# A change to a kernel

A Trainium2 kernel in raw Bass. Each change is traced through the code before it is run; then its result is given, and at the end why.

## The inputs

From the reference program:

~~~python
D_MODEL = 1024
BATCH = 1
SEQ = 512
DEPTH = 2
N_A_LAYERS = DEPTH // 2
N_B_LAYERS = DEPTH - N_A_LAYERS
NORM_EPS = 1e-6
RWKV_HEAD = 64
RWKV_HEADS = D_MODEL // RWKV_HEAD
DECAY_LORA = max(32, int(round(1.8 * (D_MODEL ** 0.5) / 32)) * 32)
AAA_LORA = max(32, int(round(1.8 * (D_MODEL ** 0.5) / 32)) * 32)
GATE_LORA = max(32, int(round(0.6 * (D_MODEL ** 0.8) / 32)) * 32)
GN_EPS = RWKV_HEAD * 1e-5
N_SHIFT_MIX = 6
DIL_PATTERNS = ((128, 1), (512, 4), (2048, 16))
N_DIL_GROUPS = len(DIL_PATTERNS)
DIL_HEADS = 8
DIL_HEAD_DIM = 64
Q_WIDTH = N_DIL_GROUPS * DIL_HEADS * DIL_HEAD_DIM
ATTN_OUT_WIDTH = DIL_HEADS * DIL_HEAD_DIM
N_EXPERT_GROUPS = 4
EXPERTS_PER_GROUP = 4
N_EXPERTS = N_EXPERT_GROUPS * EXPERTS_PER_GROUP
TOP_K_INNER = 2
EXPERT_HIDDEN = D_MODEL // 2
kernel_name = "yoco_rwkv7_dilated_hmoe"
~~~

The reference program's inputs, by name, type and shape:

~~~text
x: float32 [1, 512, 1024]
norm_mix_g: float32 [2, 1024]
norm_ffn_g: float32 [2, 1024]
rwkv_mu: float32 [1, 6, 1024]
rwkv_w_r: float32 [1, 1024, 1024]
rwkv_w_k: float32 [1, 1024, 1024]
rwkv_w_v: float32 [1, 1024, 1024]
rwkv_w0: float32 [1, 1024]
rwkv_w1: float32 [1, 1024, 64]
rwkv_w2: float32 [1, 64, 1024]
rwkv_a0: float32 [1, 1024]
rwkv_a1: float32 [1, 1024, 64]
rwkv_a2: float32 [1, 64, 1024]
rwkv_g1: float32 [1, 1024, 160]
rwkv_g2: float32 [1, 160, 1024]
rwkv_k_k: float32 [1, 1024]
rwkv_k_a: float32 [1, 1024]
rwkv_r_k: float32 [1, 16, 64]
rwkv_ln_w: float32 [1, 1024]
rwkv_ln_b: float32 [1, 1024]
rwkv_w_o: float32 [1, 1024, 1024]
kv_norm_g: float32 [1024]
w_kv: float32 [1024, 3072]
attn_w_q: float32 [1, 1024, 1536]
attn_w_o: float32 [1, 512, 1024]
moe_w_grp: float32 [2, 1024, 4]
moe_b_grp: float32 [2, 4]
moe_w_exp: float32 [2, 1024, 16]
moe_b_exp: float32 [2, 16]
moe_w_gate: float32 [2, 16, 1024, 512]
moe_w_up: float32 [2, 16, 1024, 512]
moe_w_down: float32 [2, 16, 512, 1024]
final_norm_g: float32 [1024]
~~~

## The kernel

This version passes the check below. Parts that the changes do not touch are left out, as marked.

~~~python
import concourse.bass as bass
from concourse import mybir
from contextlib import ExitStack
fp32 = mybir.dt.float32
i32 = mybir.dt.int32
fp32r = mybir.dt.float32r
ALU = mybir.AluOpType
ACT = mybir.ActivationFunctionType
AX = mybir.AxisListType
P = 128
T = 512
D = 1024
J = T // P
KT = D // P
HD = 64
H = D // HD
LORA = 64
GLORA = 160
C = 64
NC = T // C
SLAB = 4096
# ... lines 22 to 24 left out
MU, W0, A0, KK_, KA_, RK_, GMIX, GFFN, GKV = 0, 48, 56, 64, 72, 80, 88, 104, 120
class Chain:
    def __init__(self, eng, sem):
        self.eng, self.sem, self.base, self.n = eng, sem, 0, 0
# ... lines 29 to 38 left out
        self.before, self.per = self.base + self.n, per
# ... lines 40 to 52 left out
    def sb(self, name, shape, dt=fp32):
        return self.enter_context(self.nc.sbuf_tensor(self.stage + name, shape, dt))
    def ps(self, name, shape, dt=fp32):
        return self.enter_context(self.nc.psum_tensor(self.stage + name, shape, dt))
    def sem(self, name):
        self.sems.append(self.nc.alloc_semaphore(self.stage + name))
        return self.sems[-1]
def rwkv_project(nc, io, g, rw):
    with Scope(nc, "project") as s:
# ... lines 62 to 64 left out
        ring = [s.sb(f"ring{i}", [P, SLAB]) for i in range(2)]
        lh = s.sb("lora_hidden", [P, 2, T])
        parrow = s.sb("parrow", [P, P])
        ss = s.sb("ss", [P, J])
# ... lines 69 to 72 left out
        xhat = k[:, :, :].rearrange("p a b -> p (a b)").rearrange("p (j d) -> p j d", j=J)
# ... lines 74 to 83 left out
        bank = g["bank"]
        x_in, par_in, lora_g, lora_wa = map(s.sem, ["x_in", "par_in", "lora_g", "lora_wa"])
        slab_in = [s.sem(f"slab_in{i}") for i in range(2)]
        sumsq, rms, rstd_ok, xhat_ok = map(s.sem, ["sumsq", "rms", "rstd_ok", "xhat_ok"])
        par_tr, par_ok, tr, ev_t, xx_ok, zero_ok = map(s.sem, ["par_tr", "par_ok", "tr", "ev_t", "xx_ok", "zero_ok"])
        mixed, unit, ev_act, ev_dve, g_stored, v_stored = map(s.sem, ["mixed", "unit", "ev_act", "ev_dve", "g_stored", "v_stored"])
        order = [("g", 5), ("v", 3), ("w", 1), ("a", 4), ("k", 2), ("r", 0)]
# ... lines 91 to 96 left out
        def evacuated(eng, u):
            eng.wait_ge(ev_act if allk[u] == "A" else ev_dve, allk[:u + 1].count(allk[u]))
        block = s.enter_context(nc.Block())
        @block.sync
        def _(sp):
            sp.dma_start(xtok, io["x"].rearrange("b (j p) d -> p (b j) d", p=P)).then_inc(x_in, 16)
            rows = [(MU, io["rwkv_mu"].rearrange("a m (k c) -> (a m k) c", c=P)), (W0, io["rwkv_w0"].rearrange("a (k c) -> (a k) c", c=P)),
# ... lines 104 to 140 left out
        def _(pe):
# ... lines 142 to 144 left out
            for kt in range(KT):
                if kt == KT - 1:
                    pe.wait_ge(par_ok, 1)
                for j in range(J):
                    last = nc.tensor.transpose(bank[kt][:, P * j:P * j + P], xhat[:, j, P * kt:P * kt + P], g["ident"][:, :])
                last.then_inc(tr, 1)
            seen = set()
            def begin(u):
# ... lines 153 to 157 left out
            for i, (name, mu) in enumerate(order):
# ... lines 159 to 164 left out
                if name == "g":
                    pe.wait_ge(lora_g, 48)
                    for m, (lo, n) in enumerate([(0, P), (P, GLORA - P)]):
                        b = begin(u)
                        for kt in range(KT):
                            mix(kt)
                            last = nc.tensor.matmul(b[0:n, :], g1[:, kt, lo:lo + n], x[:, kt, :], start=kt == 0, stop=kt == KT - 1)
# ... lines 172 to 182 left out
                elif name == "v":
                    for j in range(J):
                        for half in range(2):
# ... lines 186 to 189 left out
                            for kt in range(KT):
                                mix(kt)
                                last = nc.tensor.matmul(b[:, :], x[:, kt, P * j:P * j + P], wv[:, kt, :], start=kt == 0, stop=kt == KT - 1)
                            last.then_inc(unit, 1)
                            u += 1
                elif name in "wa":
# ... lines 196 to 199 left out
                    for kt in range(KT):
                        mix(kt)
                        last = nc.tensor.matmul(b[0:LORA, :], l1[:, kt, :], x[:, kt, :], start=kt == 0, stop=kt == KT - 1)
# ... lines 203 to 210 left out
                else:
                    for m in range(KT):
# ... lines 213 to 217 left out
                        for kt in range(KT):
                            mix(kt)
                            last = nc.tensor.matmul(b[:, :], wm[:, kt, P * (m % 4):P * (m % 4) + P], x[:, kt, :], start=kt == 0, stop=kt == KT - 1)
# ... lines 221 to 276 left out
            nc.vector.tensor_copy(g["par"][:, :], bank[7][:, 0:P]).then_inc(par_ok, 1)
# ... lines 278 to 286 left out
                nc.vector.tensor_scalar(xT[:, kt, 1:T + 1], bank[kt][:, :], g["par"][:, GMIX + kt:GMIX + kt + 1], None, ALU.mult).then_inc(ev_t, 1)
# ... lines 288 to 301 left out
                    nc.vector.scalar_tensor_tensor(out=xm[i % 2][:, kt, :], in0=xx[:, kt, :], scalar=g["par"][:, MU + KT * mu + kt:MU + KT * mu + kt + 1],
                                                   in1=xT[:, kt, 1:T + 1], op0=ALU.mult, op1=ALU.add).then_inc(mixed, 1)
# ... lines 304 to 306 left out
def rwkv_operands(nc, io, g, rw):
    with Scope(nc, "operands") as s:
# ... lines 309 to 312 left out
        bank = g["bank"]
        small, n_ok, sq_ok, sum_ok, root_ok, cs_ok, ex_ok = map(s.sem, ["small", "n_ok", "sq_ok", "sum_ok", "root_ok", "cs_ok", "ex_ok"])
        rcp, nn_ok, rate_ok, k_ok, rk_ok, bonus_mm, order, exp_ok = map(s.sem, ["rcp", "nn_ok", "rate_ok", "k_ok", "rk_ok", "bonus_mm", "dve_order", "exp_ok"])
        block = s.enter_context(nc.Block())
        @block.vector
        def _(dve):
            ch = Chain(dve, order)
            par = g["par"]
# ... lines 321 to 350 left out
            for m in range(KT):
                dve.wait_ge(nn_ok, m + 1)
                last = nc.vector.scalar_tensor_tensor(out=a[:, m, :], in0=n[:, m, :], scalar=-1.0, in1=a[:, m, :], op0=ALU.mult, op1=ALU.mult)
# ... lines 354 to 373 left out
        def _(pe):
# ... lines 375 to 379 left out
            for m in range(KT):
                pe.wait_ge(rk_ok, m + 1)
                for j in range(J):
                    last = nc.tensor.matmul(bank[0][:, H * j + 2 * m:H * j + 2 * m + 2], tmp[:, m, j:T:J], hsel[:, m, :], start=True, stop=True)
            last.then_inc(bonus_mm, 1)
def rwkv_chunks(nc, io, g, rw):
    PAIRS, GP = H // 2, 4
    with Scope(nc, "chunks") as s:
# ... lines 388 to 394 left out
        be = s.sb("be", [P, PAIRS, 2, C])
# ... lines 396 to 400 left out
        bank = g["bank"]
        names = ["ar_ok", "bk_ok", "bks_ok", "lh_ok", "mm_done", "n_done", "t_done", "tm_ok", "me_ok", "ne_ok", "te_ok", "q_ok", "nq_done", "nt_done", "td_ok", "nd_ok",
                 "nq_ev", "nt_ev", "o1_done", "z_ev", "yp_ev", "fe_done", "fe_ev_d", "fe_ev_a", "o2_done", "so_ev", "dec_ok", "v_in", "y_st"]
        sem = {x: s.sem(x) for x in names}
        setup, zeroed, turn = s.sem("setup"), s.sem("zeroed"), s.sem("turn")
        heads = lambda b: slice(b, H, 2)
        half = lambda b: slice(C * b, C * b + C)
# ... lines 408 to 419 left out
        def _(sp):
            for x in ["v_in", "y_st"]:
                sp.sem_inc(sem[x], 1)
            with sp.Fori(0, NC) as c:
                wait = waiter(sp, c)
                wait("o2_done", 2, 0)
                src = io["v_dram"][bass.ds(c * C, C), :]
# ... lines 427 to 432 left out
        def _(pool):
# ... lines 434 to 439 left out
            with pool.Fori(0, NC) as c:
# ... lines 441 to 444 left out
                at = bass.ds(c * C, C)
# ... lines 446 to 473 left out
        def _(act):
# ... lines 475 to 477 left out
            with act.Fori(0, NC) as c:
                wait = waiter(act, c)
                for b in range(2):
                    wait("t_done", 2, b + 1)
                    src = bank[6 + b][:, :].rearrange("p (m r k) -> p m r k", m=GP, r=2)
# ... lines 483 to 491 left out
                for lv in range(5):
                    for gr in range(2):
                        wait("nt_done", 10, 2 * lv + gr + 1)
                        src = bank[4 + gr][:, 0:GP * C].rearrange("p (h t) -> p h t", h=GP)
# ... lines 496 to 506 left out
        def _(dve):
# ... lines 508 to 513 left out
            with dve.Fori(0, NC) as c:
# ... lines 515 to 523 left out
                for lv in range(6):
                    for gr in range(2):
                        wait("nq_done", 12, 2 * lv + gr + 1)
                        b = bank[6 + gr][:, :].rearrange("p (h x t) -> p h x t", h=GP, x=2)
                        at = pairs(gr)
# ... lines 529 to 563 left out
        def _(pe):
# ... lines 565 to 570 left out
            with pe.Fori(0, NC) as c:
# ... lines 572 to 582 left out
                for q in QUARTERS:
                    for place in range(GP * q, GP * q + GP):
                        h, par = head(place)
# ... lines 586 to 590 left out
                for place in range(H):
                    h, par = head(place)
# ... lines 593 to 641 left out
def rwkv_finish(nc, io, g, rw):
    h = g["h"]
    with Scope(nc, "finish") as s:
        big = lambda x: rw[x][:, :, :].rearrange("p a b -> p (a b)").rearrange("p (j d) -> p j d", j=J)
        y, v, gate, sq, zT = big("r"), big("k"), big("w"), big("a"), rw["n"]
        ring = [rw[x][:, :, :] for x in ["e1", "e2"]]
# ... lines 648 to 650 left out
        bank = g["bank"]
        y_in, vg_in, h_in, wo_in, order, mu_ok, cent_ok, sq_ok, var_ok, root_ok = map(
            s.sem, ["y_in", "vg_in", "h_in", "wo_in", "order", "mu_ok", "cent_ok", "sq_ok", "var_ok", "root_ok"])
        rstd_ok, normed, z_ok, tr, ev_a, ev_d, o_done, h_ok, pool_order, ln_in = map(
            s.sem, ["rstd_ok", "normed", "z_ok", "tr", "ev_a", "ev_d", "o_done", "h_ok", "pool_order", "ln_in"])
# ... lines 656 to 670 left out
        def _(dve):
# ... lines 672 to 682 left out
            for j in range(J):
# ... lines 684 to 686 left out
                nc.vector.reciprocal(var[:, j, :], var[:, j, :]).then_inc(rstd_ok, 1)
# ... lines 688 to 692 left out
            for kt in range(1, KT, 2):
                dve.wait_ge(tr, kt + 1)
                nc.vector.tensor_copy(zT[:, kt, :], bank[kt][:, :]).then_inc(ev_d, 1)
            dve.wait_ge(h_in, 16)
            for u in range(2 * J):
                dve.wait_ge(o_done, u + 1)
                hh = h[:, u // 2, 512 * (u % 2):512 * (u % 2) + 512]
                nc.vector.tensor_tensor(hh, bank[u][:, :], hh, ALU.add).then_inc(h_ok, 1)
        @block.gpsimd
        def _(pool):
            ch = Chain(pool, pool_order)
            pool.wait_ge(ln_in, 32)
            for j in range(J):
                pool.wait_ge(rstd_ok, j + 1)
# ... lines 707 to 710 left out
        def _(act):
            for j in range(J):
                act.wait_ge(cent_ok, j + 1)
                nc.scalar.activation(sq[:, j, :], y[:, j, :], ACT.Square).then_inc(sq_ok, 1)
            for j in range(J):
                act.wait_ge(var_ok, j + 1)
                nc.scalar.activation(var[:, j, :], var[:, j, :], ACT.Sqrt, scale=1.0 / HD, bias=g["eps"][:, 1:2]).then_inc(root_ok, 1)
            for kt in range(0, KT, 2):
                act.wait_ge(tr, kt + 1)
                nc.scalar.activation(zT[:, kt, :], bank[kt][:, :], ACT.Copy).then_inc(ev_a, 1)
        @block.tensor
        def _(pe):
            pe.wait_ge(z_ok, J)
            for kt in range(KT):
                for j in range(J):
                    last = nc.tensor.transpose(bank[kt][:, P * j:P * j + P], y[:, j, P * kt:P * kt + P], g["ident"][:, :])
                last.then_inc(tr, 1)
            pe.wait_ge(ev_a, KT // 2)
            pe.wait_ge(ev_d, KT // 2)
            pe.wait_ge(wo_in, 32)
            for u in range(2 * J):
                for kt in range(KT):
                    last = nc.tensor.matmul(bank[u][:, :], zT[:, kt, P * (u // 2):P * (u // 2) + P], ring[u % 2][:, kt, :], start=kt == 0, stop=kt == KT - 1)
                last.then_inc(o_done, 1)
def moe(nc, io, g, layer):
    h, bank = g["h"], g["bank"]
    NE, NG, EG = 16, 4, 4
    FH = D // 2
    SPLITS = 4
    PIECE = 2048
    with Scope(nc, f"moe{layer}") as s:
# ... lines 742 to 744 left out
        raw = [s.sb(f"raw{i}", [P, PIECE]) for i in range(6)]
        whi = [s.sb(f"whi{i}", [P, PIECE], fp32r) for i in range(SPLITS)]
        wlo = [s.sb(f"wlo{i}", [P, PIECE], fp32r) for i in range(SPLITS)]
        xg = s.sb("xg", [P, D])
        xhi = [s.sb(f"xhi{i}", [P, KT, P], fp32r) for i in range(2)]
        xlo = [s.sb(f"xlo{i}", [P, KT, P], fp32r) for i in range(2)]
# ... lines 751 to 757 left out
        ss, rstd = s.sb("ss", [P, J]), s.sb("rstd", [P, J])
# ... lines 759 to 774 left out
        par_in, sumsq, rms, rstd_ok, xhat_ok, xn_ok, xn_st, tr, ev_a, ev_d, lg_done, order = map(
            s.sem, ["par_in", "sumsq", "rms", "rstd_ok", "xhat_ok", "xn_ok", "xn_st", "tr", "ev_a", "ev_d", "lg_done", "order"])
        gs_ok, eg_ok, d_ok, e2_ok, ms_ok, rank_done, pos_ok, tok_zero, tok_st, tok_in, tok_tr, idx_ok, zero_ok = map(
            s.sem, ["gs_ok", "eg_ok", "d_ok", "e2_ok", "ms_ok", "rank_done", "pos_ok", "tok_zero", "tok_st", "tok_in", "tok_tr", "idx_ok", "zero_ok"])
        comb_in = [s.sem(f"comb_in{i}") for i in range(J)]
        comb_ok, turn = s.sem("comb_ok"), s.sem("turn")
        def loop_sems(tag):
            r = {x: s.sem(tag + x) for x in ["hi_ok", "split_ok", "piece_used", "xt_done", "xh_ok", "xl_ok", "sg_ok", "hid_ok", "ht_done", "hh_ok", "hl_ok",
# ... lines 783 to 790 left out
        def start(eng, m, names):
            for x in names:
                eng.sem_inc(m[x], {"split_ok": 6, "piece_used": m["lead"]}.get(x, 1))
# ... lines 794 to 799 left out
        def split_hi(act, m, n, slot, uses):
            act.wait_ge(m["raw_in"][slot % 6], uses * 16)
            act.wait_ge(m["piece_used"], n + 1)
            nc.scalar.activation(whi[slot % SPLITS][:, :], raw[slot % 6][:, :], ACT.Copy).then_inc(m["hi_ok"], 1)
        def split_lo(dve, m, n, slot):
            dve.wait_ge(m["hi_ok"], n + 2)
            nc.vector.tensor_tensor(wlo[slot % SPLITS][:, :], raw[slot % 6][:, :], whi[slot % SPLITS][:, :].bitcast(fp32), ALU.subtract).then_inc(m["split_ok"], 1)
        def product(pe, m, n, slot, b, hi, lo, k0, begin, end):
# ... lines 808 to 813 left out
            ins.then_inc(m["piece_used"], 1)
        def pe_tokens(pe, m, c):
            pe.wait_ge(m["xg_in"], c * 16 + 16)
            pe.wait_ge(m["xl_ok"], c * 2 + 1)
# ... lines 818 to 826 left out
        def pe_gate(pe, m, c, x, half, n, slot):
            if half == 0:
                pe.wait_ge(m["xl_ok"], c * 2 + 3)
# ... lines 830 to 840 left out
        def act_tokens(act, m, c, x):
            act.wait_ge(m["xt_done"], c + 2)
            for b in range(2):
                nc.scalar.activation(xhi[x][:, 4 * b:4 * b + 4, :], bank[b][:, :].rearrange("p (k t) -> p k t", k=4), ACT.Copy).then_inc(m["xh_ok"], 1)
        def dve_tokens(dve, m, c, x):
            for b in range(2):
                dve.wait_ge(m["xh_ok"], c * 2 + b + 2)
                nc.vector.tensor_tensor(xlo[x][:, 4 * b:4 * b + 4, :], bank[b][:, :].rearrange("p (k t) -> p k t", k=4),
                                        xhi[x][:, 4 * b:4 * b + 4, :].bitcast(fp32), ALU.subtract).then_inc(m["xl_ok"], 1)
        def act_gate(act, m, c, n):
            act.wait_ge(m["piece_used"], n + m["lead"] + 1)
            act.wait_ge(m["hid_ok"], c + 1)
            nc.scalar.activation(sg[:, :], bank[2][:, :], ACT.Silu).then_inc(m["sg_ok"], 1)
        def dve_up(dve, m, c, n):
            dve.wait_ge(m["piece_used"], n + m["lead"] + 1)
# ... lines 856 to 858 left out
        def act_hidden(act, m, c):
            act.wait_ge(m["ht_done"], c + 2)
            nc.scalar.activation(hhi[:, :, :], bank[4][:, :].rearrange("p (k t) -> p k t", k=4), ACT.Copy).then_inc(m["hh_ok"], 1)
        def dve_hidden(dve, m, c):
            dve.wait_ge(m["hh_ok"], c + 2)
            nc.vector.tensor_tensor(hlo[:, :, :], bank[4][:, :].rearrange("p (k t) -> p k t", k=4), hhi[:, :, :].bitcast(fp32),
                                    ALU.subtract).then_inc(m["hl_ok"], 1)
        def act_output(act, m, c, half, n):
            act.wait_ge(m["piece_used"], n + m["lead"] + 1)
            if half == 0:
                act.wait_ge(m["y_st"], c * 16 + 1)
            nc.scalar.activation(yo[:, 512 * half:512 * half + 512], bank[5 + half][:, :], ACT.Copy).then_inc(m["y_ok"], 1)
# ... lines 871 to 919 left out
        def _(pool):
# ... lines 921 to 946 left out
            def outputs(rows):
                for j in range(J):
                    for k in range(2):
                        dst = (xn if k == 0 else xnT2)[:, j, :]
                        pool.indirect_dma_start(dst, None, rows, bass.IndirectOffsetOnAxis(ap=pos[:, k, j:j + 1], axis=0)).then_inc(comb_in[j], 16)
# ... lines 952 to 958 left out
        def _(act):
            start(act, main, ["hi_ok", "xh_ok", "sg_ok", "hh_ok", "y_ok", "y_st"])
            for j in range(J):
                nc.scalar.activation(yo[:, :], h[:, j, :], ACT.Square, accum_out=ss[:, j:j + 1]).then_inc(sumsq, 1)
                act.wait_ge(sumsq, j + 1)
            nc.scalar.activation(ss[:, :], ss[:, :], ACT.Sqrt, scale=1.0 / D, bias=g["eps"][:, 0:1]).then_inc(rms, 1)
            act.wait_ge(xn_ok, J)
            act.dma_start(xn_dram.rearrange("(p j) d -> p j d", j=J), xn[:, :, :]).then_inc(xn_st, 16)
            for kt in range(0, KT, 2):
                act.wait_ge(tr, kt + 1)
                nc.scalar.activation(xnT[:, kt, :], bank[kt][:, :], ACT.Copy).then_inc(ev_a, 1)
            act.wait_ge(gs_ok, 1)
            nc.scalar.activation(v16[0][:, :, :], v16[0][:, :, :], ACT.Exp).then_inc(eg_ok, 1)
            act.wait_ge(d_ok, 1)
# ... lines 973 to 977 left out
            def round_(e, x):
                first, last = (isinstance(e, int) and e == v for v in (0, NE - 1))
# ... lines 980 to 1015 left out
        def _(dve):
            start(dve, main, ["split_ok", "xl_ok", "hid_ok", "hl_ok"])
            dve.wait_ge(rms, 1)
            nc.vector.reciprocal(rstd[:, :], ss[:, :]).then_inc(rstd_ok, 1)
            dve.wait_ge(rstd_ok, 1)
# ... lines 1021 to 1023 left out
            for kt in range(1, KT, 2):
                dve.wait_ge(tr, kt + 1)
                nc.vector.tensor_copy(xnT[:, kt, :], bank[kt][:, :]).then_inc(ev_d, 1)
# ... lines 1027 to 1038 left out
            V.tensor_tensor(v16[0][:, :, :], gl, over(gm), ALU.subtract).then_inc(gs_ok, 1)
# ... lines 1040 to 1054 left out
            V.tensor_tensor(dd[:, :], m2[:, :], m1[:, :], ALU.subtract).then_inc(d_ok, 1)
# ... lines 1056 to 1090 left out
            def round_(e, x):
                first, last = (isinstance(e, int) and e == v for v in (0, NE - 1))
                todo = ([] if first else [piece(e, x, k) for k in (4, 5)]) + [piece(e + 1, 1 - x, k) for k in range(2 if last else 4)]
                lo = lambda: split_lo(dve, main, *todo.pop(0)[:2])
# ... lines 1095 to 1099 left out
                if not last:
# ... lines 1101 to 1107 left out
            with overflow(dve):
                start(dve, more, ["split_ok", "xl_ok", "hid_ok", "hl_ok"])
                def further_round(e, b, c):
                    dve_tokens(dve, more, c, 0)
                    for k in range(6):
                        split_lo(dve, more, c * 6 + k, k)
# ... lines 1114 to 1116 left out
            for j in range(J):
                dve.wait_ge(comb_in[j], 32)
                for k in range(2):
                    src = (xn if k == 0 else xnT2)[:, j, :]
                    V.scalar_tensor_tensor(out=h[:, j, :], in0=src, scalar=wgt[:, k, j:j + 1], in1=h[:, j, :], op0=ALU.mult, op1=ALU.add).then_inc(comb_ok, 1)
                    dve.wait_ge(comb_ok, 2 * j + k + 1)
        @block.tensor
        def _(pe):
            start(pe, main, ["piece_used", "xt_done", "ht_done"])
            pe.wait_ge(xn_ok, J)
            for kt in range(KT):
                for j in range(J):
                    last = nc.tensor.transpose(bank[kt][:, P * j:P * j + P], xn[:, j, P * kt:P * kt + P], g["ident"][:, :])
                last.then_inc(tr, 1)
            pe.wait_ge(ev_a, KT // 2)
            pe.wait_ge(ev_d, KT // 2)
            pe.wait_ge(par_in, 80)
            for j in range(J):
                for kt in range(KT):
                    last = nc.tensor.matmul(bank[0][:, (NG + NE) * j:(NG + NE) * (j + 1)], xnT[:, kt, P * j:P * j + P], wr[:, kt, :], start=kt == 0, stop=kt == KT - 1)
            last.then_inc(lg_done, 1)
# ... lines 1138 to 1144 left out
            def round_(e, x):
                first, last = (isinstance(e, int) and e == v for v in (0, NE - 1))
                k = iter(range(6))
                at = lambda: piece(e, x, next(k))[:2]
                pe_gate(pe, main, e, x, 0, *at())
                if not first:
                    pe_hidden(pe, main, e - 1)
                pe_gate(pe, main, e, x, 1, *at())
                if not first:
                    for half in range(2):
                        pe_down(pe, main, e - 1, half, *at())
                if not last:
                    pe_tokens(pe, main, e + 1)
                for half in range(2):
                    pe_up(pe, main, e, x, half, *at())
# ... lines 1160 to 1163 left out
            with overflow(pe):
                start(pe, more, ["piece_used", "xt_done", "ht_done"])
                pe.wait_ge(main["y_ok"], 2 * NE + 1)
                def further_round(e, b, c):
                    pe_tokens(pe, more, c)
                    for k, part in enumerate([pe_gate, pe_up]):
# ... lines 1170 to 1173 left out
                        pe_down(pe, more, c, half, c * 6 + (4 + half), 4 + half)
                each_further(pe, further_round)
def attention(nc, io, g):
    h, bank = g["h"], g["bank"]
    G, AH = 3, 8
    W = AH * HD
    SCALE = HD ** -0.5
# ... lines 1181 to 1195 stand in the diff
        negm = s.sb("negm", [P, G, J, AH])
# ... lines 1197 to 1212 stand in the diff
        def projected(u):
            gi, kind, i = u // 12, u % 12 // 4, u % 4
# ... lines 1215 to 1230 stand in the diff
            ch.inc(nc.gpsimd.memset(mask[0][:, :, :], 0.0))
            ch.inc(nc.gpsimd.memset(mask[1][:, :], 0.0))
            ch.inc(nc.gpsimd.memset(mask[2][:, :], 1.0))
            ch.link(nc.gpsimd.memset(residue[:, :], 0.0))
            def keep(m, op, fill, base, pattern, per_partition):
                ch.link(nc.gpsimd.affine_select(out=m, in_=m, compare_op=op, fill=fill, base=base, pattern=pattern, channel_multiplier=per_partition))
            m0 = mask[0][:, :, :].rearrange("p j (i k) -> p j i k", i=J)
            window = P
            keep(m0, ALU.is_ge, FAR, 0, [[1, J], [-1, J], [-J, P]], J)
            keep(m0, ALU.is_ge, FAR, window, [[-1, J], [1, J], [J, P]], -J)
            keep(mask[1][:, :], ALU.is_ge, FAR, 0, [[-1, P]], 1)
            keep(mask[2][:, :], ALU.is_ge, 0.0, 0, [[-1, P]], 1)
            r4 = residue[:, :].rearrange("p (a b) -> p a b", b=4)
            nc.gpsimd.affine_select(out=r4, in_=r4, compare_op=ALU.not_equal, fill=1.0, base=0, pattern=[[0, P // 4], [-1, 4]],
                                    channel_multiplier=1).then_inc(mask_ok, 1)
# ... lines 1246 to 1261 stand in the diff
                    act.wait_ge(o_done, u - 1)
                nc.scalar.activation(pT[u % 2], bank[3 + u % 2][:, :], ACT.Copy).then_inc(pt_ok, 1)
            for u, (gi, hh, js) in enumerate(units):
                act.wait_ge(max_ok, u + 1)
                if u >= 2:
                    act.wait_ge(t_done, u - 1)
                n = T // len(js)
                for i, j in enumerate(js):
                    ins = nc.scalar.activation(pr[u % 2][:, n * i:n * i + n], sm[u % 2][:, n * i:n * i + n], ACT.Exp,
                                               bias=negm[:, gi, j, hh:hh + 1], accum_out=lsum[:, gi, j, hh:hh + 1])
# ... lines 1272 to 1283 stand in the diff
            dve.wait_ge(rms, 1)
            V.reciprocal(rstd[:, :], ss[:, :]).then_inc(rstd_ok, 1)
# ... lines 1286 to 1297 stand in the diff
            ch.link(V.tensor_scalar(mask[2][:, :], mask[2][:, :], 1.0, -FAR, ALU.subtract, ALU.mult))
            def output(u):
                gi, hh, js = units[u]
                dve.wait_ge(o_done, u + 1)
                src = bank[5 + u % 2][:, 0:HD * len(js)].rearrange("p (j v) -> p j v", j=len(js))
                V.tensor_copy(oacc[gi][:, js[0]:js[0] + len(js), HD * hh:HD * hh + HD], src).then_inc(o_ev, 1)
            dve.wait_ge(ev_a, NPROJ // 2)
            for u, (gi, hh, js) in enumerate(units):
# ... lines 1306 to 1308 left out
                if gi == 0:
                    V.scalar_tensor_tensor(out=sm[u % 2], in0=bank[u % 3][:, :], scalar=SCALE, in1=mask[0][:, js[0], :], op0=ALU.mult, op1=ALU.add).then_inc(sm_ok, 1)
                    dve.wait_ge(sm_ok, u + 1)
                    V.tensor_reduce(out=negm[:, gi, js[0], hh:hh + 1], in_=sm[u % 2], axis=AX.X, op=ALU.max, negate=True).then_inc(max_ok, 1)
                else:
                    v3 = lambda x: x.rearrange("p (j t) -> p j t", j=J)
                    V.scalar_tensor_tensor(out=v3(sm[u % 2]), in0=v3(bank[u % 3][:, :]), scalar=SCALE,
                                           in1=mask[gi][:, :].rearrange("p (x t) -> p x t", x=1).to_broadcast([P, J, P]), op0=ALU.mult, op1=ALU.add).then_inc(sm_ok, 1)
                    dve.wait_ge(sm_ok, u + 1)
# ... lines 1318 to 1323 stand in the diff
            dve.wait_ge(max_ok, NU)
            ch.link(V.tensor_tensor(least[:, :, :], negm[:, 0, :, :], negm[:, 1, :, :], ALU.min))
            ch.link(V.tensor_tensor(least[:, :, :], least[:, :, :], negm[:, 2, :, :], ALU.min))
            for gi in range(G):
                ins = V.tensor_tensor(negm[:, gi, :, :], negm[:, gi, :, :], least[:, :, :], ALU.subtract)
                if gi < G - 1:
                    ch.inc(ins)
                else:
                    ch.wait()
                    ins.then_inc(d_ok, 1)
            dve.wait_ge(e_ok, 1)
            for gi in range(G):
                ch.link(V.tensor_tensor(lsum[:, gi, :, :], lsum[:, gi, :, :], negm[:, gi, :, :], ALU.mult))
# ... lines 1337 to 1339 left out
            for gi in range(G):
                ch.link(V.tensor_tensor(negm[:, gi, :, :], negm[:, gi, :, :], den[:, :, :], ALU.mult))
            dve.wait_ge(o_ev, NU)
            heads = lambda t, j: t[:, j, :].rearrange("p (h v) -> p h v", h=AH)
            for j in range(J):
                for gi in range(G):
                    ch.link(V.tensor_tensor(heads(oacc[gi], j), heads(oacc[gi], j),
# ... lines 1347 to 1358 stand in the diff
            pe.wait_ge(xhat_ok, J)
            for kt in range(KT):
# ... lines 1361 to 1381 stand in the diff
            nc.tensor.matmul(bank[7][:, 0:P], residue[:, :], residue[:, :], start=True, stop=True).then_inc(res_mm, 1)
            def scores(u):
                gi, hh, js = units[u]
                rows = slice(HD * (hh % 2), HD * (hh % 2) + HD)
                if u >= 3:
                    pe.wait_ge(sm_ok, u - 2)
                for i, j in enumerate(js):
                    q = qT[gi][rows, hh // 2, P * j:P * j + P]
                    out, k = (bank[u % 3][:, :], kT[gi][rows, hh // 2, :]) if gi == 0 else (bank[u % 3][:, P * i:P * i + P], kT[gi][rows, hh // 2, P * j:P * j + P])
                    ins = nc.tensor.matmul(out, q, k, start=True, stop=True)
                ins.then_inc(s_done, 1)
            def values(u):
                gi, hh, js = units[u]
# ... lines 1395 to 1397 left out
                for i in range(J):
                    out = bank[5 + u % 2][:, 0:HD] if gi == 0 else bank[5 + u % 2][:, HD * i:HD * i + HD]
                    ins = nc.tensor.matmul(out, pT[u % 2][:, P * i:P * i + P], vv[gi][:, i, HD * hh:HD * hh + HD],
                                           start=gi > 0 or i == 0, stop=gi > 0 or i == J - 1)
# ... lines 1402 to 1404 left out
            for u in range(NU):
# ... lines 1406 to 1410 left out
                for i in range(J):
                    ins = nc.tensor.transpose(bank[3 + u % 2][:, P * i:P * i + P], pr[u % 2][:, P * i:P * i + P], g["ident"][:, :])
                ins.then_inc(t_done, 1)
                if u >= 1:
                    values(u - 1)
            values(NU - 1)
            pe.wait_ge(comb_ok, J)
            for b in range(W // P):
# ... lines 1419 to 1432 stand in the diff
    with Scope(nc, "final") as s:
        gb = s.sb("gb", [P, D])
        junk = s.sb("junk", [P, D])
        ss, rstd = s.sb("ss", [P, J]), s.sb("rstd", [P, J])
        g_in, sumsq, rms, rstd_ok, done, stored = map(s.sem, ["g_in", "sumsq", "rms", "rstd_ok", "done", "stored"])
        block = s.enter_context(nc.Block())
# ... lines 1439 to 1446 left out
        def _(act):
            for j in range(J):
                nc.scalar.activation(junk[:, :], h[:, j, :], ACT.Square, accum_out=ss[:, j:j + 1]).then_inc(sumsq, 1)
                act.wait_ge(sumsq, j + 1)
            nc.scalar.activation(ss[:, :], ss[:, :], ACT.Sqrt, scale=1.0 / D, bias=g["eps"][:, 0:1]).then_inc(rms, 1)
        @block.vector
        def _(dve):
            dve.wait_ge(rms, 1)
            nc.vector.reciprocal(rstd[:, :], ss[:, :]).then_inc(rstd_ok, 1)
            dve.wait_ge(rstd_ok, 1)
# ... lines 1457 to 1460 left out
def build(nc, io, out):
    top = Scope(nc, "all")
    with top:
        g = {
            "ident": top.sb("ident", [P, P]), "par": top.sb("par", [P, P]), "eps": top.sb("eps", [P, 2]),
            "blockones": top.sb("blockones", [P, P]), "chmask": top.sb("chmask", [P, P]), "upper": top.sb("upper", [P, P]), "ones": top.sb("ones", [P, P]), "h": top.sb("h", [P, J, D]),
            "ident2": top.sb("ident2", [P, C]), "down4": top.sb("down4", [P, 4]), "base16": top.sb("base16", [P, 16]), "tokid": top.sb("tokid", [P, J]), "ints": top.sb("ints", [P, 16], i32), "lowmask": top.sb("lowmask", [C, C]), "bonus": top.sb("bonus", [P, J, H]),
            "bank": [top.ps(f"bank{i}", [P, 512]) for i in range(8)],
            "ready": top.sem("constants_ready"),
        }
        io["g_dram"] = nc.dram_tensor("g_dram", [T, D], fp32).ap()
        for i in range(2):
            io[f"xn_dram{i}"] = nc.dram_tensor(f"xn_dram{i}", [T, D], fp32).ap()
            io[f"tok_dram{i}"] = nc.dram_tensor(f"tok_dram{i}", [16 * T, 1], fp32).ap()
            io[f"out_dram{i}"] = nc.dram_tensor(f"out_dram{i}", [16 * T, D], fp32).ap()
        io["y_dram"] = nc.dram_tensor("y_dram", [T, D], fp32).ap()
        io["v_dram"] = nc.dram_tensor("v_dram", [T, D], fp32).ap()
        with nc.Block() as block:
            @block.gpsimd
            def _(pool):
# ... lines 1481 to 1496 left out
                for rows, base in ((P, C), (C, 0)):
                    for x in range(2):
                        keep(g["chmask"][0:rows, C * x:C * x + C], 0.0, ALU.is_ge, base - 1 + x, 1, -1)
# ... lines 1500 to 1503 left out
        with Scope(nc, "rwkv") as s:
            rw = {n: s.sb("rw_" + n, [P, KT, T]) for n in "rkwa"}
            rwkv_project(nc, io, g, rw)
            for x in ["n", "e1", "e2", "tmp"]:
                rw[x] = s.sb("rw_" + x, [P, KT, T])
# ... lines 1509 to 1539 left out
    arrays, io = {}, {}
# ... lines 1541 to 1543 left out
        io[name] = nc.dram_tensor(f"in_{name}_dram", a.shape, _mybir.dt.from_np(a.dtype), kind="ExternalInput").ap()
# ... lines 1545 to 1548 left out
~~~

## The check

Each version is built for the chip and then run in the instruction-level simulator with its race detector on. The run must end, and the outputs must be finite and agree with the reference within bounds. A version can fail by a data race, a semaphore race, a deadlock, NaN or inf, wrong values, a read of memory that it has not written, or a refusal by the build. The simulator fills memory that was never written with NaN and refuses most reads of bytes that still belong to an earlier tile.

## Change 1, to the kernel above

~~~diff
--- before.py
+++ after.py
@@ -1181,15 +1181,16 @@
     FAR = -1.0e30
     with Scope(nc, "attn") as s:
         xhat = s.sb("xhat", [P, J, D])
-        xk = s.sb("xk", [P, KT, T])
-        xq = s.sb("xq", [P, KT, T])
-        ring = [s.sb(f"ring{i}", [P, KT, W]) for i in range(3)]
+        whi = [s.sb(f"whi{i}", [P, 4, W], fp32r) for i in range(2)]
+        wlo = [s.sb(f"wlo{i}", [P, 4, W], fp32r) for i in range(2)]
         kT = [s.sb(f"kT{i}", [P, AH // 2, T]) for i in range(G)]
         qT = [s.sb(f"qT{i}", [P, AH // 2, T]) for i in range(G)]
         vv = [s.sb(f"v{i}", [P, J, W]) for i in range(G)]
-        sm, pr, pT = ([xhat[:, n, 512 * i:512 * i + 512] for i in range(2)] for n in range(3))
-        oacc = [xk[:, 0:4, :], xk[:, 4:8, :], xq[:, 0:4, :]]
-        oT = xq[:, 4:8, :]
+        sm, pr = ([xhat[:, n, 512 * i:512 * i + 512] for i in range(2)] for n in range(2))
+        pTb = s.sb("pT", [P, 2, T])
+        pT = [pTb[:, i, :] for i in range(2)]
+        ol = s.sb("ol", [P, W // P, T], fp32r)
+        raw = [xhat[:, 2 * i:2 * i + 2, :].rearrange("p a b -> p (a b)").rearrange("p (k n) -> p k n", k=4) for i in range(2)]
         mask = [s.sb("mask0", [P, J, T]), s.sb("mask1", [P, P]), s.sb("mask2", [P, P])]
         residue = s.sb("residue", [P, P])
         ss, rstd = s.sb("ss", [P, J]), s.sb("rstd", [P, J])
@@ -1197,16 +1198,51 @@
         lsum = s.sb("lsum", [P, G, J, AH])
         least = s.sb("least", [P, J, AH])
         den = s.sb("den", [P, J, AH])
-        sumsq, rms, rstd_ok, xhat_ok, tr, xk_ok, xq_ok, unit, ev_a, ev_d = map(
-            s.sem, ["sumsq", "rms", "rstd_ok", "xhat_ok", "tr", "xk_ok", "xq_ok", "unit", "ev_a", "ev_d"])
+        sumsq, rms, rstd_ok, xhat_ok, tr, xh_ok, xl_ok, unit, ev_a, ev_d = map(
+            s.sem, ["sumsq", "rms", "rstd_ok", "xhat_ok", "tr", "xh_ok", "xl_ok", "unit", "ev_a", "ev_d"])
         pool_order, mask_ok, res_mm, m2_ok, s_done, sm_ok, max_ok, p_ok, t_done, pt_ok, o_done, o_ev = map(
             s.sem, ["pool_order", "mask_ok", "res_mm", "m2_ok", "s_done", "sm_ok", "max_ok", "p_ok", "t_done", "pt_ok", "o_done", "o_ev"])
-        order, d_ok, e_ok, w_ok, comb_ok, otr, ot_a, ot_d, out_done, h_ok = map(
-            s.sem, ["order", "d_ok", "e_ok", "w_ok", "comb_ok", "otr", "ot_a", "ot_d", "out_done", "h_ok"])
-        slab_in = [s.sem(f"slab_in{i}") for i in range(3)]
+        order, d_ok, e_ok, w_ok, comb_ok, otr, out_done, h_ok = map(
+            s.sem, ["order", "d_ok", "e_ok", "w_ok", "comb_ok", "otr", "out_done", "h_ok"])
+        piece_in = [s.sem(f"piece_in{i}") for i in range(2)]
+        hi_ok, lo_ok, piece_used, oh_ok, ol_ok = map(s.sem, ["hi_ok", "lo_ok", "piece_used", "oh_ok", "ol_ok"])
         units = [(0, hh, (j,)) for hh in range(AH) for j in range(J)] + [(gi, hh, tuple(range(J))) for gi in (1, 2) for hh in range(AH)]
         NU = len(units)
         NPROJ = 12 * G
+        pieces = [(gi, kind, kh) for gi in range(G) for kind in range(3) for kh in range(2)]
+        NP = len(pieces)
+        def source(n):
+            if n >= NP:
+                return io["attn_w_o"][0][:, W * (n - NP):W * (n - NP) + W]
+            gi, kind, kh = pieces[n]
+            rows = slice(P * 4 * kh, P * 4 * kh + P * 4)
+            return (io["w_kv"][rows, W * gi:W * gi + W], io["attn_w_q"][0, rows, W * gi:W * gi + W], io["w_kv"][rows, W * (G + gi):W * (G + gi) + W])[kind]
+        def raw_of(n):
+            return vv[1 + n][:, :, :] if n < 2 else raw[n % 2]
+        def gain(n, k):
+            gi, kind, kh = pieces[n]
+            at = (GMIX + KT if kind == 1 else GKV) + 4 * kh + k
+            return g["par"][:, at:at + 1]
+        def split_hi(act, n):
+            act.wait_ge(piece_in[n % 2], 16 * (n // 2 + 1))
+            if n >= 2:
+                if n % 2:
+                    act.wait_ge(unit, 4 * ((n - 3) // 2 + 1))
+                else:
+                    act.wait_ge(piece_used, n // 2)
+            for k in range(4):
+                ins = nc.scalar.activation(whi[n % 2][:, k, :], raw_of(n)[:, k, :], ACT.Copy, scale=gain(n, k) if n < NP else 1.0)
+            ins.then_inc(hi_ok, 1)
+        def split_lo(dve, n):
+            dve.wait_ge(hi_ok, n + 1)
+            for k in range(4):
+                ins = nc.vector.scalar_tensor_tensor(out=wlo[n % 2][:, k, :], in0=raw_of(n)[:, k, :], scalar=gain(n, k) if n < NP else 1.0,
+                                                     in1=whi[n % 2][:, k, :].bitcast(fp32), op0=ALU.mult, op1=ALU.subtract)
+            ins.then_inc(lo_ok, 1)
+        with nc.sbuf_tensor("attn_xhi", [P, KT, T], fp32r) as xhi, nc.sbuf_tensor("attn_xlo", [P, KT, T], fp32r) as xlo:
+            pass
+        oacc = [s.sb(f"oacc{i}", [P, J, W]) for i in range(G)]
+        oh = s.sb("oh", [P, W // P, T], fp32r)
         block = s.enter_context(nc.Block())
         def evacuated(eng, u):
             eng.wait_ge(ev_d if u % 2 else ev_a, u // 2 + 1)
@@ -1215,16 +1251,12 @@
             return (kT, qT, vv)[kind][gi][:, i, :]
         @block.sync
         def _(sp):
-            def load(i, src, k, need):
-                if need:
-                    sp.wait_ge(unit, need)
-                sp.dma_start(ring[i][:, :, :] if k == KT else ring[i][:, :, :].rearrange("p a b -> p (a b)").rearrange("p (a b) -> p a b", a=k),
-                             src.rearrange("(k p) n -> p k n", p=P)).then_inc(slab_in[i], 16)
-            for gi in range(G):
-                for i, src in enumerate([io["w_kv"][:, W * gi:W * gi + W], io["attn_w_q"][0, :, W * gi:W * gi + W],
-                                         io["w_kv"][:, W * (G + gi):W * (G + gi) + W]]):
-                    load(i, src, KT, 12 * (gi - 1) + 4 * (i + 1) if gi else 0)
-            load(0, io["attn_w_o"][0], W // P, 12 * (G - 1) + 4)
+            for n in range(NP + 2):
+                if n in (2, 3):
+                    sp.wait_ge(tr, KT)
+                if n >= 4:
+                    sp.wait_ge(lo_ok, n - 1)
+                sp.dma_start(raw_of(n), source(n).rearrange("(k p) n -> p k n", p=P)).then_inc(piece_in[n % 2], 16)
         @block.gpsimd
         def _(pool):
             ch = Chain(pool, pool_order)
@@ -1246,16 +1278,21 @@
         @block.scalar
         def _(act):
             for j in range(J):
-                nc.scalar.activation(xq[:, 0:2, :].rearrange("p a b -> p (a b)"), h[:, j, :], ACT.Square, accum_out=ss[:, j:j + 1]).then_inc(sumsq, 1)
+                nc.scalar.activation(kT[0][:, 0:2, :].rearrange("p a b -> p (a b)"), h[:, j, :], ACT.Square, accum_out=ss[:, j:j + 1]).then_inc(sumsq, 1)
                 act.wait_ge(sumsq, j + 1)
             nc.scalar.activation(ss[:, :], ss[:, :], ACT.Sqrt, scale=1.0 / D, bias=g["eps"][:, 0:1]).then_inc(rms, 1)
+            split_hi(act, 0)
+            split_hi(act, 1)
             for kt in range(KT):
                 act.wait_ge(tr, kt + 1)
-                act.wait_ge(xk_ok, kt + 1)
-                nc.scalar.activation(xq[:, kt, :], bank[kt][:, :], ACT.Copy, scale=g["par"][:, GMIX + KT + kt:GMIX + KT + kt + 1]).then_inc(xq_ok, 1)
-            for u in range(0, NPROJ, 2):
-                act.wait_ge(unit, u + 1)
-                nc.scalar.activation(projected(u), bank[u % 8][:, :], ACT.Copy).then_inc(ev_a, 1)
+                nc.scalar.activation(xhi[:, kt, :], bank[kt][:, :], ACT.Copy).then_inc(xh_ok, 1)
+            for sl in range(NPROJ // 4):
+                split_hi(act, 2 * sl + 2)
+                for u in (4 * sl, 4 * sl + 2):
+                    act.wait_ge(unit, u + 1)
+                    nc.scalar.activation(projected(u), bank[u % 8][:, :], ACT.Copy).then_inc(ev_a, 1)
+                if sl < NPROJ // 4 - 1:
+                    split_hi(act, 2 * sl + 3)
             def transposed(u):
                 act.wait_ge(t_done, u + 1)
                 if u >= 2:
@@ -1272,12 +1309,14 @@
                 ins.then_inc(p_ok, 1)
                 if u >= 1:
                     transposed(u - 1)
+                if u == 2:
+                    split_hi(act, NP + 1)
             transposed(NU - 1)
             act.wait_ge(d_ok, 1)
             nc.scalar.activation(negm[:, :, :, :], negm[:, :, :, :], ACT.Exp, scale=-1.0).then_inc(e_ok, 1)
-            for b in range(0, 4, 2):
+            for b in range(4):
                 act.wait_ge(otr, b + 1)
-                nc.scalar.activation(oT[:, b, :], bank[b][:, :], ACT.Copy).then_inc(ot_a, 1)
+                nc.scalar.activation(oh[:, b, :], bank[b][:, :], ACT.Copy).then_inc(oh_ok, 1)
         @block.vector
         def _(dve):
             V = nc.vector
@@ -1286,12 +1325,18 @@
             dve.wait_ge(rstd_ok, 1)
             for j in range(J):
                 V.tensor_scalar(xhat[:, j, :], h[:, j, :], rstd[:, j:j + 1], None, ALU.mult).then_inc(xhat_ok, 1)
+            split_lo(dve, 0)
+            split_lo(dve, 1)
             for kt in range(KT):
-                dve.wait_ge(tr, kt + 1)
-                V.tensor_scalar(xk[:, kt, :], bank[kt][:, :], g["par"][:, GKV + kt:GKV + kt + 1], None, ALU.mult).then_inc(xk_ok, 1)
-            for u in range(1, NPROJ, 2):
-                dve.wait_ge(unit, u + 1)
-                V.tensor_copy(projected(u), bank[u % 8][:, :]).then_inc(ev_d, 1)
+                dve.wait_ge(xh_ok, kt + 1)
+                V.tensor_tensor(xlo[:, kt, :], bank[kt][:, :], xhi[:, kt, :].bitcast(fp32), ALU.subtract).then_inc(xl_ok, 1)
+            for sl in range(NPROJ // 4):
+                split_lo(dve, 2 * sl + 2)
+                for u in (4 * sl + 1, 4 * sl + 3):
+                    dve.wait_ge(unit, u + 1)
+                    V.tensor_copy(projected(u), bank[u % 8][:, :]).then_inc(ev_d, 1)
+                if sl < NPROJ // 4 - 1:
+                    split_lo(dve, 2 * sl + 3)
             ch = Chain(dve, order)
             dve.wait_ge(res_mm, 1)
             ch.link(V.tensor_tensor(mask[2][:, :], bank[7][:, 0:P], mask[2][:, :], ALU.mult))
@@ -1318,6 +1363,8 @@
                     V.tensor_reduce(out=negm[:, gi, :, hh], in_=v3(sm[u % 2]), axis=AX.X, op=ALU.max, negate=True).then_inc(max_ok, 1)
                 if u >= 2:
                     output(u - 2)
+                if u == 2:
+                    split_lo(dve, NP + 1)
             output(NU - 2)
             output(NU - 1)
             dve.wait_ge(p_ok, NU)
@@ -1347,12 +1394,12 @@
                                             negm[:, gi, j, :].rearrange("p (h x) -> p h x", x=1).to_broadcast([P, AH, HD]), ALU.mult))
                 ch.link(V.tensor_tensor(oacc[0][:, j, :], oacc[0][:, j, :], oacc[1][:, j, :], ALU.add))
                 V.tensor_tensor(oacc[0][:, j, :], oacc[0][:, j, :], oacc[2][:, j, :], ALU.add).then_inc(comb_ok, 1)
-            for b in range(1, 4, 2):
-                dve.wait_ge(otr, b + 1)
-                V.tensor_copy(oT[:, b, :], bank[b][:, :]).then_inc(ot_d, 1)
+            for b in range(4):
+                dve.wait_ge(oh_ok, b + 1)
+                V.tensor_tensor(ol[:, b, :], bank[b][:, :], oh[:, b, :].bitcast(fp32), ALU.subtract).then_inc(ol_ok, 1)
             for u in range(2 * J):
                 dve.wait_ge(out_done, u + 1)
-                hh = h[:, u // 2, 512 * (u % 2):512 * (u % 2) + 512]
+                hh = h[:, u % J, 512 * (u // J):512 * (u // J) + 512]
                 V.tensor_tensor(hh, bank[u][:, :], hh, ALU.add).then_inc(h_ok, 1)
         @block.tensor
         def _(pe):
@@ -1361,21 +1408,28 @@
                 for j in range(J):
                     last = nc.tensor.transpose(bank[kt][:, P * j:P * j + P], xhat[:, j, P * kt:P * kt + P], g["ident"][:, :])
                 last.then_inc(tr, 1)
-            for u in range(NPROJ):
-                gi, kind, i = u // 12, u % 12 // 4, u % 4
-                b = bank[u % 8]
-                if u >= 8:
-                    evacuated(pe, u - 8)
-                else:
-                    pe.wait_ge(xq_ok, KT)
-                if i == 0:
-                    pe.wait_ge(slab_in[kind], 16 * (gi + 1))
-                x = xq if kind == 1 else xk
-                for kt in range(KT):
-                    w = ring[kind][:, kt, :]
-                    a, c = (x[:, kt, P * i:P * i + P], w) if kind == 2 else (w[:, P * i:P * i + P], x[:, kt, :])
-                    last = nc.tensor.matmul(b[:, :], a, c, start=kt == 0, stop=kt == KT - 1)
-                last.then_inc(unit, 1)
+            def three_passes(out, a, b, begin, end):
+                nc.tensor.matmul(out, a[0], b[0], start=begin, stop=False)
+                nc.tensor.matmul(out, a[0], b[1], start=False, stop=False)
+                return nc.tensor.matmul(out, a[1], b[0], start=False, stop=end)
+            for n, (gi, kind, kh) in enumerate(pieces):
+                pe.wait_ge(lo_ok, n + 1)
+                for i in range(4):
+                    u = n // 2 * 4 + i
+                    if kh == 0:
+                        if u >= 8:
+                            evacuated(pe, u - 8)
+                        elif u == 0:
+                            pe.wait_ge(xl_ok, KT)
+                    for k in range(4):
+                        x = [v[:, 4 * kh + k, P * i:P * i + P] if kind == 2 else v[:, 4 * kh + k, :] for v in (xhi, xlo)]
+                        w = [v[n % 2][:, k, :] if kind == 2 else v[n % 2][:, k, P * i:P * i + P] for v in (whi, wlo)]
+                        a, c = (x, w) if kind == 2 else (w, x)
+                        last = three_passes(bank[u % 8][:, :], a, c, kh == 0 and k == 0, kh == 1 and k == 3)
+                    if kh == 1:
+                        last.then_inc(unit, 1)
+                    elif i == 3:
+                        last.then_inc(piece_used, 1)
             pe.wait_ge(mask_ok, 1)
             pe.wait_ge(ev_a, NPROJ // 2)
             pe.wait_ge(ev_d, NPROJ // 2)
@@ -1419,14 +1473,13 @@
                 for j in range(J):
                     ins = nc.tensor.transpose(bank[b][:, P * j:P * j + P], oacc[0][:, j, P * b:P * b + P], g["ident"][:, :])
                 ins.then_inc(otr, 1)
-            pe.wait_ge(ot_a, 2)
-            pe.wait_ge(ot_d, 2)
-            pe.wait_ge(slab_in[0], 16 * (G + 1))
-            wo = ring[0][:, :, :].rearrange("p a b -> p (a b)").rearrange("p (a b) -> p a b", a=W // P)
+            pe.wait_ge(oh_ok, W // P)
+            pe.wait_ge(ol_ok, W // P)
+            pe.wait_ge(lo_ok, NP + 2)
             for u in range(2 * J):
+                half, j = u // J, u % J
                 for kt in range(W // P):
-                    ins = nc.tensor.matmul(bank[u][:, :], oT[:, kt, P * (u // 2):P * (u // 2) + P], wo[:, kt, 512 * (u % 2):512 * (u % 2) + 512],
-                                           start=kt == 0, stop=kt == W // P - 1)
+                    ins = three_passes(bank[u][:, :], [v[:, kt, P * j:P * j + P] for v in (oh, ol)], [v[half][:, kt, :] for v in (whi, wlo)], kt == 0, kt == W // P - 1)
                 ins.then_inc(out_done, 1)
 def final_norm(nc, io, g, out):
     h = g["h"]
~~~

### Trace

1. The hunks in order:
- Allocation: `xk`, `xq` and `ring` go. New are `whi`/`wlo` (2 x 8 KiB each, fp32r), `pTb` (4 KiB), `ol` (8 KiB) and `raw`, a view of `xhat`. `sm`/`pr` stay in `xhat` rows 0 and 1.
- Semaphores and helpers: `slab_in` becomes `piece_in[0..1]`. `hi_ok`, `lo_ok`, `piece_used`, `oh_ok` and `ol_ok` appear, with `source`, `raw_of`, `gain`, `split_hi` and `split_lo`. `xhi`/`xlo` are allocated and released, then `oacc` and `oh` are allocated.
- SP: 20 loads of [128,4,512].
- ACT: square scratch moves to `kT[0]`; it writes `xhi`, `whi` and `oh`.
- DVE: writes `xlo`, `wlo` and `ol`; the order of the `h` tiles changes.
- PE: three fp32r passes, 18 pieces, units over banks 0 to 7, then the output product.

2. Space. Out go 16+16+48 = 80 KiB. In come 32 (`whi`/`wlo`), 4, 8 and one 32 KiB region shared by `xhi`/`xlo` and `oacc`/`oh`: 76 KiB. The total shrinks by 4 KiB, so space closes.

3. Does the shared region collide? `xhi` and `xlo` are 16 KiB each; `oacc` takes 24 and `oh` 8. The first `oacc` write is `output(0)` on DVE, after DVE has passed `wait_ge(unit, 36)` for u=35. `unit` 36 comes from the last PE matmul of piece 17, the last reader of `xhi`/`xlo`. `oh` is written after `otr`, later still. Each name is written before it is read: `xhi` by ACT, `xlo` by DVE, and PE waits `xl_ok` 8, which is transitive over `xh_ok`. No read under one name follows a write under the other.

4. Does `xhat` reuse collide? Loads 2 and 3 overwrite `xhat` after `sp.wait_ge(tr, KT)`, so all transposes have read it. Load n>=4 waits `lo_ok` n-1, meaning split_lo(n-2) is finished, and that one waited `hi_ok` n-1, so both readers of the slot are done: n=4 waits 3, n=10 waits 9, n=19 waits 18. Piece 18 occupies rows 0 and 1, where `sm` and `pr` lie. DVE's split_lo(18) (sl=8) waits `hi_ok` 19 and precedes every `sm` write; ACT's `pr` write waits `max_ok`, later on DVE. Piece 19 occupies rows 2 and 3, free now that `pT` has moved. Closed.

5. Pieces 0 and 1 land in `vv[1]`, `vv[2]`. Their first other writers are units 20 and 32 upward, which need PE past `lo_ok` 2. Closed.

6. Weight slots. `whi[n%2]` for even n needs piece n-2 (kh=0) consumed: `piece_used` n//2. n=2 waits 1, given after piece 0; n=10 waits 5, piece 8; n=18 waits 9, piece 16. For odd n: n=3 waits `unit` 4, n=9 waits 16, n=19 waits 36, matching pieces 1, 7 and 17. `wlo` follows through `hi_ok`. Closed.

7. Could the loop deadlock? At sl=0 ACT needs load 2 and `piece_used` 1. PE piece 0 needs `lo_ok` 1 and `xl_ok` 8, which DVE gives before split_lo(2). Piece 1 needs `lo_ok` 2, already given. Units 1..4 follow, then split_hi(3) has `unit` 4. At sl=4 split_hi(10) needs piece 8, whose `lo_ok` 9 was given at sl=3, and piece 9's `lo_ok` 10 came from the trailing split at sl=3. At sl=8, pieces 16 and 17 are split; piece 19 is taken at u==2 by both engines. No cycle.

8. PSUM. Each u has its own bank: start at kh=0,k=0 in the first pass, stop at kh=1,k=3 in the last. Four groups are open in four different banks, so the zero-region rule of the Trainium skill (PSUM) is not hit. For u>=8, `evacuated(pe, u-8)` guards the bank at kh=0; u=0 waits `xl_ok` 8, after all eight transposed banks are read.

9. Values. `gain` picks GMIX+KT for q and GKV otherwise, indexed 4*kh+k, which matches weight row tile 4*kh+k. The lo part is raw*gain-hi. Dropping lo*lo is a small error. Output: u//J is the column half, u%J the token tile, in both PE and DVE; `whi[0]` holds piece 18 (columns 0:512), `whi[1]` piece 19. PE waits `lo_ok` 20. Agreed.

10. Operands. ACT and DVE write fp32r to SBUF; PE reads fp32r for both sides, as `moe` sets up. DVE takes one PSUM input in `xlo` and `ol`. Subtractions read fp32 through bitcast. No illegal operand is visible.

11. Semaphore `piece_in[0]`: it receives 16 from each of loads 0, 2, 4 and so on. ACT waits `16 * (n // 2 + 1)`: 16 for n=0, 32 for n=2. Is load 0 always complete, and ACT past the wait for 16, before load 2 can increment? Load 2 is held only by `tr` >= 8. The chain to that is: ACT `rms`, DVE `rstd_ok`, DVE `xhat_ok` 4, PE transposes into eight separate banks, `tr` 8. No PE transpose waits for ACT's copy of an earlier bank. DVE issues the `xhat` writes before split_lo(0), and ACT incremented `rms` before split_hi(0). Nothing in that chain waits for `piece_in` or `hi_ok`.

12. So SP may issue load 2 while load 0 is in flight and ACT still stands at `wait_ge(piece_in[0], 16)`. Does the shared SP queue order them? The Trainium skill (DMA: Bandwidth & Descriptors) says that a DMA counts 16 separate engine completions, that completion is not FIFO per issuing engine, and that two DMAs in flight on one semaphore can satisfy the earlier wait with a mixture. ACT could then read part of `vv[1]` before it lands. The same holds for loads 1 and 3 on `piece_in[1]`.

13. Are later loads exposed too? Load 4 waits `lo_ok` 3, which needs `hi_ok` 3, hence ACT past `piece_in[0]` >= 32. Load 5 waits `lo_ok` 4, hence past `piece_in[1]` >= 32. From n=4 on each semaphore has one load in flight. Only 2 and 3 lack the link. The old ring held reloads by `unit`, which PE gives only after passing the `slab_in` wait, so this is new.

14. Timing makes the overlap unlikely: loads 0 and 1 start with the block while four squares and four scalings pass first. A detector that follows ordering rather than times still sees an increment unordered with the wait for 16. The final order and values would otherwise hold. The forecast is a semaphore race on `piece_in[0]` between load 2's increment and `split_hi(act, 0)`; the remaining doubt is whether the detector sees it when the run itself keeps them apart.

Verdict before the run: it fails with a semaphore race (chance of passing: 27 in 100).

### Result

The version failed with a semaphore race.

~~~text
SemaphoreRace: SP (I-4111) increments semaphore 131:attn_piece_in0 from 16 to 32 and is not ordered after Activation (I-4182)'s wait for it >= 16, which can be met by SP (I-4108) (incremented it to 16) and also by this update: on hardware the wait may pass after either.
~~~

## Trying a fix

Steps 11 to 13 already hold this fault: semaphore 131, `attn_piece_in0`, is raised from 16 to 32 by load 2 (I-4111) under `tr` alone, unordered with `split_hi(act, 0)`'s wait for 16 (I-4182), which load 0 (I-4108) should meet; load 3 has the same gap on `piece_in[1]`.

~~~diff
--- before.py
+++ after.py
@@ -1255,5 +1255,5 @@
                 if n in (2, 3):
                     sp.wait_ge(tr, KT)
-                if n >= 4:
+                if n >= 2:
                     sp.wait_ge(lo_ok, n - 1)
                 sp.dma_start(raw_of(n), source(n).rearrange("(k p) n -> p k n", p=P)).then_inc(piece_in[n % 2], 16)
~~~

Loads 2 and 3 now also wait for `lo_ok` 1 and 2, which follow `hi_ok` 1 and 2 and so ACT's waits for 16 on both semaphores. DVE gives these counts before the `xlo` loop and needs nothing from load 2, so no cycle forms. The `tr` wait stays for `xhat`. Space and counts do not change. The remaining risk is a second fault, such as a build refusal or a value bound, that the race hid. Chance of passing: 87 in 100.

The patched version passed the check.

The run confirms that the added order closes the race and that no second fault stood behind it in this check; the patched version was not run on a chip. The patch cures the fault and mends load 3 as well. Loads 2 and 3 now also wait for DVE's first two splits, where `hi_ok` 1 and 2 would have sufficed. No other place needs mending in the printed lines.

## Why change 1 failed

The deciding rule is that, when a wait counts a load's increment, another increment which it did not count is safe only when it is ordered after that wait, or after the increments that the wait counted. The detector's message applies it. The Trainium skill (DMA: Bandwidth & Descriptors) supports it for the chip: two DMAs in flight on one semaphore can fill a wait with mixed engine completions. Before the change, reloads waited for `unit`, which PE gave after its `slab_in` wait.

The trace in hindsight. Steps 11 and 12 decided it: the chain to `tr` 8 contains neither a `piece_in` wait nor `hi_ok`, and two loads share one count. Step 13 correctly limits the gap to loads 2 and 3. The result settles step 14's doubt: the detector goes by ordering, even if the run keeps the loads apart. Load 3 on `piece_in[1]` is not in the message; the patched version orders it too, though no run tested it alone. Step 10 leaned on `moe` for the fp32r operands, and the patched version clears that doubt for the check.

To carry over. When loads gain a shared completion semaphore per slot, check for each reload, the first one especially, that its increment is ordered after the consumer's wait for the previous count, or after the increments which that wait counts. A wait that only frees the destination buffer, as `tr` does here, does not show this.
